# A change to a kernel

A Trainium2 kernel in raw Bass. Each change is traced through the code before it is run; then its result is given, and at the end why.

## The inputs

From the reference program:

~~~python
D_MODEL = 1024
BATCH = 1
SEQ = 1024
DEPTH = 2
CHUNK = 64
N_META = 16
HEAD_DIM = 64
SB_HEADS = D_MODEL // 2 // HEAD_DIM
SWA_Q_HEADS = D_MODEL // 2 // HEAD_DIM
SWA_KV_HEADS = SWA_Q_HEADS // 4
SWA_GROUP = SWA_Q_HEADS // SWA_KV_HEADS
SWA_WINDOW = 128
WINDOW_CHUNKS = SWA_WINDOW // CHUNK
SB_BLOCK = 128
ROPE_THETA = 10000.0
NORM_EPS = 1e-6
SB_WIDTH = SB_HEADS * HEAD_DIM
SWA_Q_WIDTH = SWA_Q_HEADS * HEAD_DIM
SWA_KV_WIDTH = SWA_KV_HEADS * HEAD_DIM
D_MIX = SB_WIDTH + SWA_Q_WIDTH
D_IN = 4 * SB_WIDTH + 2 * SWA_Q_WIDTH + 2 * SWA_KV_WIDTH
kernel_name = "hybrid_stickbreak_swa_sink_meta"
_drawn_inputs = setup_inputs
def setup_inputs(seed: int = 0) -> dict:
    key = jax.random.key(seed)
    ks = jax.random.split(key, 7)
    f32 = jnp.float32
    x = jax.random.normal(ks[0], (BATCH, SEQ, D_MODEL), f32)
    meta_tokens = jax.random.normal(ks[1], (N_META, D_MODEL), f32)
    norm_g = 1.0 + 0.02 * jax.random.normal(ks[2], (DEPTH, D_MODEL), f32)
    w_in = jax.random.normal(ks[3], (DEPTH, D_MODEL, D_IN), f32) * D_MODEL ** -0.5
    w_out = jax.random.normal(ks[4], (DEPTH, D_MIX, D_MODEL), f32) * D_MIX ** -0.5
    sinks = 0.5 * jax.random.normal(ks[5], (DEPTH, SWA_Q_HEADS), f32)
    final_norm_g = 1.0 + 0.02 * jax.random.normal(ks[6], (D_MODEL,), f32)
    return {"x": x, "meta_tokens": meta_tokens, "norm_g": norm_g, "w_in": w_in,
            "w_out": w_out, "sinks": sinks, "final_norm_g": final_norm_g}
def setup_inputs(seed=0):
    import zlib
    import numpy as np
    out = dict(_drawn_inputs(seed))
    spreads = {}
    factors = {'norm_g': 4.528, 'sinks': 64.0, 'final_norm_g': 7.493}
    for name, (base, spread) in spreads.items():
        noise = np.random.default_rng([zlib.crc32(name.encode()), seed]).standard_normal(out[name].shape)
        drawn = base * np.exp(spread * noise) if base else spread * noise
        out[name] = __import__('jax').numpy.asarray(drawn.astype(out[name].dtype))
    for name, factor in factors.items():
        out[name] = (out[name] * factor).astype(out[name].dtype)
    return out
~~~

## The kernel

This version passes the check below. Parts that the changes do not touch are left out, as marked.

~~~python
from contextlib import ExitStack
import numpy as np
import concourse.bass as bass
from concourse import mybir
F32 = mybir.dt.float32
F32R = mybir.dt.float32r
BF16 = mybir.dt.bfloat16
ACT = mybir.ActivationFunctionType
ALU = mybir.AluOpType
AX = mybir.AxisListType
DEPTH, D, SEQ, META = 2, 1024, 1024, 16
L = META + SEQ
HD = 64
PAIRS = 4
KT = D // 128
BLOCKS = 1 + SEQ // 128
# ... lines 17 to 20 left out
CHUNKS = [(0, 352), (352, 344), (696, 344)]
# ... lines 22 to 24 left out
Z_RING, T_RING, PT_RING, O_RING = 2, 2, 5, 2
P_RING = 4
# ... lines 27 to 30 left out
def chunk_of(token):
    return max(c for c in range(3) if CHUNKS[c][0] <= token)
# ... lines 33 to 35 left out
    step = -(-nk // (8 * n)) * 8
    cuts = list(range(0, nk, step)) + [nk]
    return [(cuts[i], cuts[i + 1]) for i in reversed(range(len(cuts) - 1))]
def tile_order():
# ... lines 40 to 43 left out
    order += [("sk", 0, 2560), ("sv", 0, 2688), ("sq", 0, 2048)]
    for s in range(PAIRS):
        order += ([("sq", s + 1, 2048 + 64 * (s + 1))] if s + 1 < PAIRS else []) + [("sg", s, 2816 + 64 * s)]
    return order
ORDER = tile_order()
TILE_OF = {(kind, p): j for j, (kind, p, _) in enumerate(ORDER)}
WEIGHT = dict(Z=1.5, T=0.6, T_meta=0.4, AV=0.6, AV_meta=0.4, SZ=1.0, SD=0.3, ST=0.7, SAV=0.5, gate=0.0)
OUT_ORDER = [0, 2, 1, 3, 4, 5, 6, 7]
def layer_steps():
    def proj(kind, p):
        j = TILE_OF[kind, p]
        return [[("proj", j, c)] for c in range(2)] + [[("proj", j, 2)] + ([("split_w", j + 2)] if j + 2 < TILES else [])]
    def sb_unit(p):
        v, q, k, g = (proj(kind, p) for kind in "vqkg")
        v[2].append(("shift_v", p))
        q[0].append(("turn_v", p, 0))
        q[1] += [("turn_v", p, 1), ("turn_v", p, 2)]
        if p == 0:
            start = [("norm", 1, 0), ("high", 1, 0), ("low", 1, 0)] + v[0] + [("norm", 2, 0)] + g[0]
            start += [("high", 2, 0), ("low", 2, 0)]
            return [start, v[1] + g[1], v[2] + g[2]] + q + k
# ... lines 65 to 80 stand in the diff
        return turn + [waiting.pop(0) for _ in range(len(waiting) - len(value))]
    def sb_attention(p):
        scores = [[("Z", p, b, i) for i in range(len(key_segments(b)))] for b in range(BLOCKS)]
        out = scores[0] + scores[1]
        for b in range(BLOCKS):
# ... lines 86 to 90 left out
            values.append(lagged([("T_meta", p, b)], [("AV_meta", p, b)]))
# ... lines 92 to 95 left out
    def swa_attention(s):
# ... lines 97 to 99 left out
        for b in range(BLOCKS):
            n = s * BLOCKS + b
            if n + 3 < PAIRS * BLOCKS:
                out.append(("SZ",) + divmod(n + 3, BLOCKS))
            out += lagged([("ST", s, b)], [("SAV", s, b)])
            if b == 0 and s:
                out.append(("gate", s - 1))
            if n + 2 < PAIRS * BLOCKS:
                out.append(("SD",) + divmod(n + 2, BLOCKS))
# ... lines 109 to 111 left out
    def merge(weighted, fill):
        total, at, n, out = sum(w for w, _ in weighted), 0.0, 0, []
        for w, step in weighted:
            out.append(step)
# ... lines 116 to 130 left out
    steps.append(("split_mix", KT - 1))
    outs = [(i, c) for i in range(KT - 2) for c in range(3)] + [(i, c) for c in range(3) for i in (KT - 2, KT - 1)]
    waiting_sum = []
    for i, c in outs:
        j = IN_TILES + i
        steps += [("proj", j, c), ("square", i, c)]
        waiting_sum.append(("sum", i, c))
# ... lines 138 to 141 left out
        if c == 2 and j + 2 < TILES:
            steps.append(("split_w", j + 2))
        if (i, c) == (KT - 2, 1):
            steps += [("norm", 0, 1), ("high", 0, 1)]
        if (i, c) == (KT - 1, 1):
            steps.append(("low", 0, 1))
    return steps
STEPS = layer_steps()
def ring_uses():
    proj, z, turn, pt, av = {}, {}, {}, {}, {}
# ... lines 152 to 158 stand in the diff
        if kind == "proj":
            proj[step] = np_
            np_ += 1
            if step[1] >= IN_TILES:
                h_at[step[1] - IN_TILES, step[2]] = len(h_at) + 1
                proj_read.append(("h_ready", len(h_at)))
            else:
                tile, p, _ = ORDER[step[1]]
# ... lines 167 to 177 stand in the diff
            z[step] = nz
            nz += 2
        elif kind == "SZ":
            z[step] = nz
            nz += 1
        elif kind in ("T", "T_meta", "ST", "turn_v", "turn_sv"):
            turn[step] = nt
            nt += 1
            if kind in ("turn_v", "turn_sv"):
                v_parts += 2 if step == ("turn_sv", 4) else 1
                turn_read.append(("v_turned", v_parts))
            else:
                copies += 2 if kind == "ST" and step[2] else 1
                turn_read.append(("pt_in", copies))
                pt_filled.append(copies)
            if kind in ("T", "T_meta", "ST"):
                key = (kind, step[1], step[2], step[4] if kind == "T" else None)
                pt[key + ((step[3],) if kind == "T" else (0,))] = npt
                npt += 1
        elif kind in ("AV", "AV_meta", "SAV"):
            av[step] = nav
            if kind == "AV":
                for h in range(2):
                    pt_left[pt[("T", step[1], step[2], step[3], h)]] = nav
# ... lines 202 to 208 stand in the diff
LAST_BLOCK = [max(b for b in range(BLOCKS) if q_start(b) < a + width) for a, width in CHUNKS]
LAST_TURN = {}
for step_ in STEPS:
# ... lines 212 to 221 left out
    if b == 1:
        return 128, META, 128 + META
    return 128, 64 + META, 192 + META
# ... lines 225 to 231 stand in the diff
    def __init__(self, sem, per_layer, before=0):
        self.sem, self.per_layer, self.before = sem, per_layer, before
    def at(self, l, k):
        return l * self.per_layer + (self.before + k)
class Chain:
    def __init__(self, eng, sem, per_layer):
        self.eng, self.sem, self.per_layer, self.k, self.l = eng, sem, per_layer, 0, 0
    def link(self, ins):
# ... lines 240 to 246 stand in the diff
        def sem(name):
            return ctx.enter_context(nc.semaphore(name))
        X = sb("X", [128, KT, L])
        UH, UL = sb("UH", [128, KT, L], F32R), sb("UL", [128, KT, L], F32R)
        mix = sb("mix", [128, KT, L])
        w_raw = sb("w_raw", [128, 2, KT, 128])
        WH, WL = sb("WH", [128, 2, KT, 128], F32R), sb("WL", [128, 2, KT, 128], F32R)
        vT = sb("vT", [128, L + 1])
        dvT = sb("dvT", [128, L])
        kv_pad = sb("kv_pad", [128, 2, L])
# ... lines 257 to 263 stand in the diff
        windowb = sb("windowb", [128, 704], BF16)
        par = sb("par", [128, 16])
        nsink = sb("nsink", [128, 8])
        eps = sb("eps", [128, 1])
        small = sb("small", [128, P_RING, 16])
        psum = ctx.enter_context(nc.psum_tensor("psum", [128, 8, 512], F32))
        banks = [psum[:, i, :] for i in range(8)]
        proj_bank, z_bank, t_bank, o_bank = banks[0:2], psum[:, 2:4, :], banks[4:6], banks[6:8]
        n = PER_LAYER
        ident_in, consts_in, window_in = sem("ident_in"), sem("consts_in"), sem("window_in")
        x_in = [sem(f"x_in{i}") for i in range(BLOCKS)]
        consts_made, pad_made = sem("consts_made"), sem("pad_made")
# ... lines 276 to 279 left out
        par_in = Tally(sem("par_in"), 16)
        w_landed = [Tally(sem(f"w_landed{i}"), landed(TILES - 2 + i)) for i in range(2)]
        wh_made = Tally(sem("wh_made"), TILES)
        wl_made = Tally(sem("wl_made"), TILES, 2)
        h_ready = Tally(sem("h_ready"), KT * 3, KT * 3)
# ... lines 285 to 291 stand in the diff
        u_scaled = Tally(sem("u_scaled"), 3 * KT)
        uh_made, ul_made_v, ul_made_g = Tally(sem("uh_made"), 6), Tally(sem("ul_made_v"), 3), Tally(sem("ul_made_g"), 3)
        q_in, k_in, v_in = (Tally(sem(s), 3 * PAIRS) for s in ("q_in", "k_in", "v_in"))
# ... lines 295 to 301 stand in the diff
        scanned = [Tally(sem(f"scanned{h}"), SCANS * PAIRS) for h in range(2)]
        pt_in = Tally(sem("pt_in"), n["pt"])
        av_done = Tally(sem("av_done"), n["av"])
        gated = Tally(sem("gated"), PAIRS)
        o_done = Tally(sem("o_done"), 2 * PAIRS * BLOCKS)
        peaked = Tally(sem("peaked"), PAIRS * BLOCKS)
        sink_exp = Tally(sem("sink_exp"), PAIRS * BLOCKS)
        weighed = Tally(sem("weighed"), PAIRS * BLOCKS)
        mh_made, ml_made = Tally(sem("mh_made"), KT), Tally(sem("ml_made"), KT - 1)
# ... lines 311 to 317 stand in the diff
            if j < IN_TILES:
                kind, _, c = ORDER[j]
                if kind in ("sq", "sg"):
                    return [(raw[:, :, 64 * i:64 * i + 64],
                             w_in[bass.ds(l, 1), :, c + 256 * i:c + 256 * i + 64].rearrange("a (k p) n -> p (a k) n", p=128))
                            for i in range(2)]
                return [(raw, w_in[bass.ds(l, 1), :, c:c + 128].rearrange("a (k p) n -> p (a k) n", p=128))]
            c = OUT_ORDER[j - IN_TILES] * 128
            w = w_out[bass.ds(l, 1), :, c:c + 128]
            return [(raw[:, 0:PAIRS, :], w[:, 0:512, :].rearrange("a (k p) n -> p (a k) n", p=128))] + [
                (raw[64 * i:64 * i + 64, PAIRS:KT, :],
                 w[:, 512 + 256 * i:768 + 256 * i, :].rearrange("a (k p) n -> p (a k) n", p=64)) for i in range(2)]
        def weights(p, b, h):
            return X[:, 4 + 2 * ((p * BLOCKS + b) % 2) + h, :]
        def window_weights(s, b):
            turn, w = (s * BLOCKS + b) % P_RING, swa_columns(b)[2]
            start = turn // 2 * (L // 2)
            return X[:, 4 + 2 * (turn % 2):6 + 2 * (turn % 2), start:start + w]
        def chunk_uses(c):
            return slice(CHUNKS[c][0], CHUNKS[c][0] + CHUNKS[c][1])
        def squared_chunk(c):
            if c:
                return mix[:, :, chunk_uses(c)]
            return Vn[:, :, :].rearrange("p a d -> p (a d)")[:, 0:KT * CHUNKS[0][1]].rearrange("p (k n) -> p k n", k=KT)
        def staged_in(b):
            if b == 0:
                return PT[0:META, 3:5, :].rearrange("p a n -> p (a n)")
            return [mix[:, 0, 0:D], mix[:, 1, 0:D], mix[:, 2, 0:D], vT[:, 1:1 + D], kv_pad[:, 0, 0:D],
                    kv_pad[:, 1, 0:D], cosT[:, 0:D], sinT[:, 0:D]][b - 1]
        def staged_out(i):
            return w_raw[:, i, :, :].rearrange("p k n -> p (k n)") if i < 2 else X[:, i, 0:D]
        def out_bank(i, half):
            return banks[(0, 4, 6)[i % 3] + half]
        block = ctx.enter_context(nc.Block())
        @block.sync
        def _(sp):
            sp.dma_start(ident[:], ident_d).then_inc(ident_in, 16)
            for b in range(BLOCKS):
                sp.dma_start(staged_in(b), x[128 * (b - 1):128 * b, :] if b else meta).then_inc(x_in[b], 16)
            with sp.Fori(0, DEPTH) as l:
                def load(j):
                    sp.wait_ge(wl_made.sem, wl_made.at(l, j - 1))
                    sp.sem_inc(passed_sp, 1)
                    for to, source in w_parts(l, j):
                        sp.dma_start(to, source).then_inc(w_landed[j % 2].sem, 16)
                def spill(i):
                    sp.wait_ge(h_ready.sem, h_ready.at(l, H_AT[i, 2] - KT * 3))
                    sp.sem_inc(passed_sp, 1)
                    t = OUT_ORDER[i]
                    sp.dma_start(h_spill[:, t, :], X[:, t, :]).then_inc(spilled.sem, 16)
# ... lines 368 to 374 left out
                sp.sem_inc(passed_sp, 1)
                sp.wait_ge(z_full.sem, z_full.at(l, Z_AT["SZ", PAIRS - 1, 0]))
                sp.sem_inc(passed_sp, 1)
                sp.wait_ge(gated.sem, gated.at(l, PAIRS - 1))
                sp.sem_inc(passed_sp, 1)
                for t in OUT_ORDER[:2]:
                    sp.dma_start(X[:, t, :], h_spill[:, t, :]).then_inc(h_back[t].sem, 16)
                sp.wait_ge(turned.sem, turned.at(l, n["turn"]))
                sp.sem_inc(passed_sp, 1)
                sp.wait_ge(av_done.sem, av_done.at(l, n["av"]))
                sp.sem_inc(passed_sp, 1)
                sp.wait_ge(gated.sem, gated.at(l, PAIRS))
                sp.sem_inc(passed_sp, 1)
                for t in OUT_ORDER[2:]:
                    sp.dma_start(X[:, t, :], h_spill[:, t, :]).then_inc(h_back[t].sem, 16)
# ... lines 390 to 398 left out
        def _(pe):
# ... lines 400 to 421 left out
            with pe.Fori(0, DEPTH) as l:
                def proj_slot(use):
                    if use >= 2:
                        name, k = PROJ_READ[use - 2]
                        pe.wait_ge(readers[name].sem, readers[name].at(l, k))
                    else:
                        pe.wait_ge(h_ready.sem, h_ready.at(l, 0))
                    return proj_bank[use % 2]
                def turn_slot(use):
                    if use >= T_RING:
                        name, k = TURN_READ[use - T_RING]
                        pe.wait_ge(readers[name].sem, readers[name].at(l, k))
                    return t_bank[use % T_RING]
                def project(step):
                    _, j, c = step
# ... lines 437 to 442 left out
                    bank = proj_slot(PROJ_AT[step])
                    width = CHUNKS[c][1]
                    for k in range(KT):
# ... lines 446 to 451 left out
                        for u in (UH, UL):
                            pe.matmul(bank[:, 0:width], WH[:, j % 2, k, :], u[:, k, chunk_uses(c)],
# ... lines 454 to 456 left out
                        if c or j:
                            ins = pe.matmul(bank[:, 0:width], WL[:, j % 2, k, :], UH[:, k, chunk_uses(c)],
                                            start=False, stop=(k == KT - 1))
                    if c == j == 0:
                        pe.wait_ge(wl_made.sem, wl_made.at(l, 1))
                        for k in range(KT):
                            ins = pe.matmul(bank[:, 0:width], WL[:, 0, k, :], UH[:, k, chunk_uses(0)],
                                            start=False, stop=(k == KT - 1))
                    ins.then_inc(proj_full.sem, 1)
                def turn_v(step):
                    _, p, part = step
                    pe.wait_ge(v_shifted.sem, v_shifted.at(l, 2 * p + 2))
                    bank = turn_slot(TURN_AT[step])
                    pe.sem_inc(passed_pe, 1)
                    if part == 2:
                        ins = pe.transpose(bank[0:META, 0:128], dvT[:, 0:META], ident[:])
                    else:
                        for i in range(4):
                            a = META + 128 * (4 * part + i)
                            ins = pe.transpose(bank[:, 128 * i:128 * i + 128], dvT[:, a:a + 128], ident[:])
                    ins.then_inc(turned.sem, 1)
                def turn_sv(step):
                    part = step[1]
                    pe.wait_ge(sv_in.sem, sv_in.at(l, 3))
                    bank = turn_slot(TURN_AT[step])
                    pe.sem_inc(passed_pe, 1)
                    if part < 2:
                        for i in range(4):
                            b = 1 + 4 * part + i
                            a = 1 + q_start(b) - (64 if b > 1 else 0)
                            ins = pe.transpose(bank[:, 128 * i:128 * i + 128], vT[:, a:a + 128], ident[:])
                    elif part < 4:
                        for i, b in enumerate(range(2 + 4 * (part - 2), min(6 + 4 * (part - 2), BLOCKS))):
                            a = 1 + q_start(b) + 64
                            ins = pe.transpose(bank[0:64, 128 * i:128 * i + 128], vT[:, a:a + 64], ident[:])
# ... lines 492 to 505 stand in the diff
                        pe.wait_ge(q_in.sem, q_in.at(l, 3 * p + 3))
                        pe.wait_ge(k_in.sem, k_in.at(l, 3 * p + 3))
                    use, (lo, hi) = Z_AT[step], key_segments(b)[i]
                    for h in range(2):
                        if use + h >= Z_RING:
                            pe.wait_ge(z_read.sem, z_read.at(l, use + h - Z_RING + 1))
                        if b == 0:
                            pe.sem_inc(passed_pe, 1)
                        rows = slice(64 * h, 64 * h + 64)
                        pe.matmul(z_bank[0:n_queries(b), h, 0:hi - lo],
                                  X[rows, p % 2, q_start(b):q_start(b) + n_queries(b)],
                                  X[rows, 2 + p % 2, lo:hi], start=True, stop=True).then_inc(z_full.sem, 1)
                def turn_weights(step):
                    _, p, b, h, tiles = step
                    pe.wait_ge(scanned[h].sem, scanned[h].at(l, scans_until(p, b)))
                    bank, nq = turn_slot(TURN_AT[step]), n_queries(b)
                    for i, t in enumerate(tiles):
                        a = META + 128 * (t - 1)
                        ins = pe.transpose(bank[:, i * nq:(i + 1) * nq], weights(p, b, h)[:, a:a + 128], ident[:])
                    ins.then_inc(turned.sem, 1)
                def turn_meta_weights(step):
                    _, p, b = step
                    for h in range(2):
                        pe.wait_ge(scanned[h].sem, scanned[h].at(l, scans_until(p, b)))
                    bank, nq = turn_slot(TURN_AT[step]), n_queries(b)
                    pe.sem_inc(passed_pe, 1)
                    for h in range(2):
                        ins = pe.transpose(bank[0:META, h * nq:(h + 1) * nq], weights(p, b, h)[0:nq, 0:META],
                                           ident[0:nq, 0:nq])
# ... lines 535 to 539 left out
                def stick_values(step):
                    _, p, b, tiles, first = step
# ... lines 542 to 550 left out
                def stick_meta_values(step):
                    _, p, b = step
# ... lines 553 to 560 left out
                    ins.then_inc(av_done.sem, 1)
                def window_scores(step):
                    _, s, b = step
                    if b == 0:
# ... lines 565 to 572 stand in the diff
                    z = z_bank[:, use % Z_RING, 0:2 * w]
                    q = X[:, s % 2, q_start(b):q_start(b) + nq]
                    if b > 0:
                        pe.matmul(z, identb[:], windowb[:, 0:2 * w] if b == 1 else windowb[:, 288:288 + 2 * w],
                                  start=True, stop=False)
                    for h in range(2):
                        if b > 0:
                            pe.matmul(z[0:nq, h * w:(h + 1) * w - META], q, kv_pad[:, h, band:band + w - META],
                                      start=False, stop=False)
                        ins = pe.matmul(z[0:nq, (h + 1) * w - META:(h + 1) * w], q, kv_pad[:, h, 0:META],
                                        start=(b == 0), stop=(b == 0 or h == 1))
                    ins.then_inc(z_full.sem, 1)
                def window_turn(step):
                    _, s, b = step
                    pe.wait_ge(weighed.sem, weighed.at(l, s * BLOCKS + b + 1))
                    bank, nq, (wa, wb, w) = turn_slot(TURN_AT[step]), n_queries(b), swa_columns(b)
                    pe.sem_inc(passed_pe, 1)
                    for h in range(2):
                        P = window_weights(s, b)[:, h, :]
                        if wa:
                            pe.transpose(bank[:, h * nq:(h + 1) * nq], P[0:nq, 0:128], ident[0:nq, 0:nq])
                        ins = pe.transpose(bank[0:wb, 256 + h * nq:256 + (h + 1) * nq], P[0:nq, wa:w], ident[0:nq, 0:nq])
                    ins.then_inc(turned.sem, 1)
                def window_values(step):
                    _, s, b = step
# ... lines 598 to 602 left out
                    kv = [slice(0, 64), slice(64, 128)]
# ... lines 604 to 613 left out
                for step in STEPS:
                    kind = step[0]
                    if kind == "norm":
                        norm(l, step[1], step[2])
                    elif kind == "proj":
                        project(step)
                    elif kind == "turn_v":
# ... lines 621 to 632 stand in the diff
                        turn_weights(step)
                    elif kind == "T_meta":
                        turn_meta_weights(step)
                    elif kind == "AV":
# ... lines 637 to 647 left out
            for i in range(BLOCKS - 1):
# ... lines 649 to 654 left out
                for half in range(2):
                    for k in range(4):
                        ins = pe.transpose(out_bank(i, half)[:, 128 * k:128 * k + 128], mix[:, 4 * half + k, a:a + 128],
                                           ident[:])
                    ins.then_inc(out_turned, 1)
        @block.scalar
        def _(act):
            def root(l, c, ahead):
# ... lines 663 to 665 left out
                act.activation(PT[:, 0, 0:CHUNKS[c][1]], z_bank[:, c % 2, 0:CHUNKS[c][1]], ACT.Abs_reciprocal_sqrt,
                               bias=eps[:, 0:1]).then_inc(rooted.sem, 1)
            def high(l, c, ahead):
                for i in range(2):
                    act.wait_ge(u_scaled.sem, u_scaled.at(l, KT * (c + 3 * ahead) + 4 * (i + 1)))
                    act.activation(UH[:, 4 * i:4 * i + 4, chunk_uses(c)], mix[:, 4 * i:4 * i + 4, chunk_uses(c)],
                                   ACT.Copy).then_inc(uh_made.sem, 1)
            act.dma_start(par[:], params[0]).then_inc(par_in.sem, 16)
            act.wait_ge(consts_made, 4)
            for use in range(0, 2 * BLOCKS, 2):
                b, nq = use // 2, n_queries(use // 2)
                act.wait_ge(in_turned, use + 1)
                act.activation(X[:, 0:4, q_start(b):q_start(b) + nq],
# ... lines 679 to 684 left out
                if b in LAST_BLOCK:
                    c = LAST_BLOCK.index(b)
                    act.wait_ge(in_copied_a, b + 1)
# ... lines 688 to 694 stand in the diff
                    _, i, c = step
                    if i == c == 0:
                        act.wait_ge(ml_made.sem, ml_made.at(l, KT - 1))
                        act.wait_ge(ml_last.sem, ml_last.at(l, 1))
                        act.dma_start(par[:], params[bass.ds(l + 1, 1), :, :].rearrange("a p n -> p (a n)"))\
                            .then_inc(par_in.sem, 16)
                    act.wait_ge(h_ready.sem, h_ready.at(l, H_AT[i, c]))
                    t = OUT_ORDER[i]
                    act.activation(mix[:, t, chunk_uses(c)], X[:, t, chunk_uses(c)], ACT.Square).then_inc(squared.sem, 1)
                def project(step):
                    _, j, c = step
                    if j >= IN_TILES:
                        return
                    kind, p, _ = ORDER[j]
                    use, width = PROJ_AT[step], CHUNKS[c][1]
                    src = proj_bank[use % 2][:, 0:width]
                    if kind == "k":
                        return
                    act.wait_ge(proj_full.sem, proj_full.at(l, use + 1))
                    if kind == "v":
                        if c == 0 and p > 0:
                            act.wait_ge(v_shifted.sem, v_shifted.at(l, 2 * p))
                        ins = act.activation(vT[:, 1 + CHUNKS[c][0]:1 + CHUNKS[c][0] + width], src, ACT.Copy)
                        ins.then_inc(v_in.sem, 1)
                    elif kind == "q":
# ... lines 720 to 723 left out
                        ins = act.activation(X[:, p % 2, chunk_uses(c)], src, ACT.Copy)
                        ins.then_inc(q_in.sem, 1)
                    elif kind == "g":
                        ins = act.activation(mix[:, p, chunk_uses(c)], src, ACT.Sigmoid)
                        ins.then_inc(g_act.sem, 1)
                        return
                    elif kind == "sg":
# ... lines 731 to 734 left out
                        ins = act.activation(X[:, 2 + p % 2, chunk_uses(c)], src, ACT.Tanh, scale=0.5)
                        ins.then_inc(g_act.sem, 1)
                        return
                    elif kind == "sk":
                        act.wait_ge(v_shifted.sem, v_shifted.at(l, 2 * PAIRS))
# ... lines 740 to 746 stand in the diff
                        before = ("Z", PAIRS - 1, 0, 0) if p == 0 else ("SZ", 0, 0) if p == 1 else ("SZ", p - 1, 0)
                        act.wait_ge(z_full.sem, z_full.at(l, Z_AT[before]))
                        ins = act.activation(X[:, p % 2, chunk_uses(c)], src, ACT.Copy)
                        ins.then_inc(sq_in.sem, 1)
                def turn_v(step):
                    _, p, part = step
# ... lines 753 to 763 left out
                def turn_sv(step):
                    part = step[1]
                    use = TURN_AT[step]
                    bank = t_bank[use % T_RING]
# ... lines 768 to 770 left out
                    if part < 2:
                        ins = act.activation(Vn[:, V_A + 4 * part:V_A + 4 * part + 4, :],
                                             bank[:, :].rearrange("k (i d) -> k i d", d=128), ACT.Copy)
                    elif part < 4:
                        count = 4 if part == 2 else 3
                        ins = act.activation(Vn[0:64, V_B + 4 * (part - 2):V_B + 4 * (part - 2) + count, :],
                                             bank[0:64, 0:128 * count].rearrange("k (i d) -> k i d", d=128), ACT.Copy)
                    else:
                        act.activation(Vn[0:META, V_META, :], bank[0:META, 0:128], ACT.Copy).then_inc(v_turned.sem, 1)
                        ins = act.activation(Vn[64:64 + META, V_B:V_B + 7, :],
                                             bank[0:META, 0:128].unsqueeze(1).to_broadcast([META, 7, 128]), ACT.Copy)
                    ins.then_inc(v_turned.sem, 1)
                def stick_scores(step):
                    _, p, b, i = step
# ... lines 785 to 794 left out
                def copy_turned(step, key, parts):
# ... lines 796 to 799 left out
                    for rows, a, width in parts:
                        act.activation(PT[0:rows, slot % PT_RING, a:a + width],
                                       t_bank[use % T_RING][0:rows, a:a + width], ACT.Copy).then_inc(pt_in.sem, 1)
                def window_scores(step):
                    _, s, b = step
# ... lines 805 to 815 left out
                def split_mix(e):
                    if e == 0:
                        act.wait_ge(proj_full.sem, proj_full.at(l, PROJ_AT["proj", IN_TILES - 1, 2] + 1))
# ... lines 819 to 822 left out
                for step in STEPS:
# ... lines 824 to 838 left out
                    elif kind == "T":
                        _, p, b, h, tiles = step
                        copy_turned(step, ("T", p, b, tiles, h), [(128, 0, len(tiles) * n_queries(b))])
                    elif kind == "T_meta":
                        _, p, b = step
# ... lines 844 to 846 left out
                    elif kind == "ST":
                        _, s, b = step
# ... lines 849 to 855 left out
            for i in range(BLOCKS - 1):
                if i == 2:
                    act.wait_ge(u_scaled.sem, u_scaled.at(DEPTH, 3 * KT))
                for half in range(2 if i < OUT_BY_ACT else 1):
                    act.wait_ge(out_turned, 2 * i + half + 1)
# ... lines 861 to 863 left out
        def _(dve):
            dve.memset(ones[:], 1.0).then_inc(consts_made, 1)
            dve.memset(vT[:, 0:1], 0.0).then_inc(consts_made, 1)
            dve.memset(eps[:], D * EPS).then_inc(consts_made, 1)
            dve.wait_ge(ident_in, 16)
            dve.tensor_copy(identb[:], ident[:]).then_inc(consts_made, 1)
            def norm(l, c, ahead):
                width = CHUNKS[c][1]
                if c == 0:
                    dve.wait_ge(par_in.sem, par_in.at(l, 16 + 16 * ahead))
                    dve.tensor_scalar(nsink[:], par[:, 8:16], -1.0, None, ALU.mult).then_inc(refined.sem, 1)
# ... lines 875 to 891 left out
            def low(l, c, ahead):
                dve.wait_ge(uh_made.sem, uh_made.at(l, 2 * (c + 1) + 6 * ahead))
                dve.wait_ge(u_scaled.sem, u_scaled.at(l, KT * (c + 1 + 3 * ahead)))
                dve.tensor_tensor(UL[:, 4:8, chunk_uses(c)], mix[:, 4:8, chunk_uses(c)],
                                  UH[:, 4:8, chunk_uses(c)].bitcast(F32), ALU.subtract).then_inc(ul_made_v.sem, 1)
# ... lines 897 to 916 left out
            dve.memset(small[0:1, 0, 0:1], 0.0).then_inc(h_ready.sem, KT * 3)
            sum_input(2)
            with dve.Fori(0, DEPTH) as l:
                chain = Chain(dve, dve_order, DVE_LINKS)
                chain.l = l
                link = chain.link
                def split_w(j):
                    dve.wait_ge(w_landed[j % 2].sem, w_landed[j % 2].at(l, landed(j)))
                    if j >= 2:
                        dve.wait_ge(proj_full.sem, proj_full.at(l, PROJ_AT["proj", j - 2, 2] + 1))
                    dve.wait_ge(wl_made.sem, wl_made.at(l, j - 1))
                    dve.tensor_copy(WH[:, j % 2, :, :], w_raw[:, j % 2, :, :]).then_inc(wh_made.sem, 1)
                def sum_squares(step):
                    _, i, c = step
# ... lines 931 to 936 left out
                    dve.tensor_tensor(dvT[:, chunk_uses(c)], before, mix[:, OUT_ORDER[i], chunk_uses(c)], ALU.add)\
                        .then_inc(summed.sem, 1)
                def project(step):
                    _, j, c = step
                    use, width = PROJ_AT[step], CHUNKS[c][1]
                    src = proj_bank[use % 2][:, 0:width]
                    if j >= IN_TILES:
                        t = OUT_ORDER[j - IN_TILES]
                        dve.wait_ge(proj_full.sem, proj_full.at(l, use + 1))
                        dve.wait_ge(h_back[t].sem, h_back[t].at(l, 16))
                        dve.tensor_tensor(X[:, t, chunk_uses(c)], src, X[:, t, chunk_uses(c)], ALU.add)\
                            .then_inc(h_ready.sem, 1)
                        return
                    kind, p, _ = ORDER[j]
                    if kind == "k":
                        dve.wait_ge(proj_full.sem, proj_full.at(l, use + 1))
# ... lines 953 to 956 left out
                        ins = dve.tensor_copy(X[:, 2 + p % 2, chunk_uses(c)], src)
                        ins.then_inc(k_in.sem, 1)
                    elif kind in ("g", "sg"):
                        dve.wait_ge(g_act.sem, g_act.at(l, 3 * (p if kind == "g" else PAIRS + p) + c + 1))
                        gate = mix[:, p, chunk_uses(c)] if kind == "g" else X[:, 2 + p % 2, chunk_uses(c)]
                        if kind == "g":
                            ins = dve.tensor_tensor(gate, src, gate, ALU.mult)
                        else:
                            ins = dve.scalar_tensor_tensor(out=gate, in0=gate, scalar=1.0, in1=src,
                                                           op0=ALU.add, op1=ALU.mult)
                        ins.then_inc(g_in.sem, 1)
                def shift_v(p):
                    dve.wait_ge(v_in.sem, v_in.at(l, 3 * p + 3))
                    if p:
                        dve.wait_ge(turned.sem, turned.at(l, TURN_AT["turn_v", p - 1, 2] + 1))
                    if p >= 2:
                        dve.wait_ge(o_done.sem, o_done.at(l, (p - 1) * BLOCKS))
# ... lines 974 to 996 stand in the diff
                        down = P[0:nq, hi - 1:(lo - 1 if lo else None):-1]
                        if i == 0:
                            top = 512 if b else 384 + META
                            edge = stick[0:nq, top - 1:top - 1 - (hi - lo):-1]
                            ins = dve.tensor_tensor_scan(down, down, edge, 1.0, ALU.mult, ALU.max)
                        else:
                            dve.wait_ge(scanned[h].sem, scanned[h].at(l, Z_AT[step] // 2))
                            ins = dve.tensor_tensor_scan(down, down, down, P[0:nq, hi:hi + 1], ALU.mult, ALU.bypass)
                        ins.then_inc(scanned[h].sem, 1)
                def stick_out(step):
                    _, p, b = step
# ... lines 1008 to 1014 left out
                    dve.scalar_tensor_tensor(out=gated, in0=o, scalar=v_end[:, p % 2, b:b + 1], in1=gated,
                                             op0=ALU.add, op1=ALU.mult).then_inc(o_done.sem, 1)
                def window_peak(step):
                    _, s, b = step
# ... lines 1019 to 1023 left out
                    link(dve.tensor_reduce(m[:, 0:2], scores, AX.X, ALU.max))
                    link(dve.scalar_tensor_tensor(out=m[:, 2:4], in0=m[:, 0:2], scalar=-SCALE, in1=sink,
                                                  op0=ALU.mult, op1=ALU.min))
                    dve.tensor_tensor(m[:, 4:6], m[:, 2:4], sink, ALU.subtract).then_inc(peaked.sem, 1)
                def window_weigh(step):
                    _, s, b = step
# ... lines 1030 to 1033 left out
                    link(dve.tensor_tensor(m[:, 10:12], m[:, 6:8], m[:, 8:10], ALU.add))
                    link(dve.reciprocal(m[:, 12:14], m[:, 10:12]))
                    P = window_weights(s, b)[0:nq]
                    dve.tensor_tensor(P, P, m[:, 12:14].unsqueeze(2).to_broadcast([nq, 2, w]), ALU.mult)\
                        .then_inc(weighed.sem, 1)
                def window_out(step):
                    _, s, b = step
# ... lines 1041 to 1044 left out
                def gate_window(s):
# ... lines 1046 to 1048 left out
                    dve.scalar_tensor_tensor(out=o, in0=o, scalar=0.5, in1=X[:, 2 + s % 2, :],
                                             op0=ALU.mult, op1=ALU.mult).then_inc(gated.sem, 1)
# ... lines 1051 to 1059 left out
                for step in STEPS:
# ... lines 1061 to 1067 left out
                    elif kind == "sum":
                        sum_squares(step)
                    elif kind == "proj":
                        project(step)
# ... lines 1072 to 1084 stand in the diff
                        stick_out(step)
                    elif kind == "SZ":
                        window_peak(step)
# ... lines 1088 to 1095 left out
                assert chain.k == DVE_LINKS, f"dve links {chain.k}"
# ... lines 1097 to 1103 left out
        def _(pool):
            pool.memset(windowb[:, 0:1], 0.0).then_inc(wl_made.sem, 2)
            pool.wait_ge(wl_made.sem, 2)
            pool.dma_start(windowb[:], window_d).then_inc(window_in, 16)
            pool.wait_ge(window_in, 16)
            def low(l, c, ahead):
                pool.wait_ge(uh_made.sem, uh_made.at(l, 2 * c + 1 + 6 * ahead))
                pool.wait_ge(u_scaled.sem, u_scaled.at(l, KT * (c + 3 * ahead) + 4))
                pool.tensor_tensor(UL[:, 0:4, chunk_uses(c)], mix[:, 0:4, chunk_uses(c)],
                                   UH[:, 0:4, chunk_uses(c)].bitcast(F32), ALU.subtract).then_inc(ul_made_g.sem, 1)
            low(0, 0, 0)
            pool.wait_ge(in_turned, 2 * BLOCKS)
            pool.memset(kv_pad[:], 0.0).then_inc(pad_made, 1)
# ... lines 1117 to 1130 left out
                                           WH[:, j % 2, :, :].bitcast(F32), ALU.subtract).then_inc(wl_made.sem, 1)
def kernel(x, meta_tokens, norm_g, w_in, w_out, sinks, final_norm_g):
    import concourse.bacc as bacc
    from concourse.bass_utils import run_bass_kernel_spmd
# ... lines 1135 to 1147 stand in the diff
    first[:64, 64:128] = MASKED
    later[:64, 128:192] = MASKED
    later[64:, 0:64] = MASKED
    window = np.concatenate([first, first, later, later], axis=1)
    arrays = {
        "x": np.asarray(x).reshape(SEQ, D),
        "meta": np.asarray(meta_tokens),
        "params": np.concatenate([
            np.concatenate([np.asarray(norm_g), np.asarray(final_norm_g)[None]]).reshape(DEPTH + 1, KT, 128).transpose(0, 2, 1),
# ... lines 1157 to 1163 stand in the diff
    aps = [nc.dram_tensor("in_" + k, a.shape, F32, kind="ExternalInput").ap() for k, a in arrays.items()]
    out = nc.dram_tensor("out", (SEQ, D), F32, kind="ExternalOutput").ap()
    spill = nc.dram_tensor("h_spill", (128, KT, L), F32, kind="Internal").ap()
    build(nc, *aps, out, spill)
    r = run_bass_kernel_spmd(nc, [{"in_" + k: a for k, a in arrays.items()}], core_ids=[0])
    return r.results[0]["out"].reshape(1, SEQ, D)
~~~

## The check

Each version is built for the chip and then run in the instruction-level simulator with its race detector on. The run must end, and the outputs must be finite and agree with the reference within bounds. A version can fail by a data race, a semaphore race, a deadlock, NaN or inf, wrong values, a read of memory that it has not written, or a refusal by the build. The simulator fills memory that was never written with NaN and refuses most reads of bytes that still belong to an earlier tile.

## Change 1, to the kernel above

~~~diff
--- before.py
+++ after.py
@@ -65,16 +65,23 @@
         return v + q + k + g
     def swa_start():
         k, v, q = proj("sk", 0), proj("sv", 0), proj("sq", 0)
-        v[0].insert(0, ("rope_k",))
+        k[1].append(("rope_k", 0))
+        k[2].append(("rope_k", 1))
+        v[0].insert(0, ("rope_k", 2))
+        q[1].append(("rope_q", 0, 0))
+        q[2].append(("rope_q", 0, 1))
         q[0] += [("turn_sv", 0), ("turn_sv", 1)]
         q[1] += [("turn_sv", 2), ("turn_sv", 3), ("turn_sv", 4)]
-        return k + v + q + [[("rope_q", 0)]]
+        return k + v + q + [[("rope_q", 0, 2)]]
     def swa_unit(s):
         g = proj("sg", s)
         if s + 1 == PAIRS:
             return g + [[("split_mix", e)] for e in range(KT - 1)]
-        g[0].insert(0, ("rope_q", s + 1))
-        return proj("sq", s + 1) + g
+        q = proj("sq", s + 1)
+        q[1].append(("rope_q", s + 1, 0))
+        q[2].append(("rope_q", s + 1, 1))
+        g[0].insert(0, ("rope_q", s + 1, 2))
+        return q + g
     def lagged(turn, value):
         for step in value:
             waiting.append(step)
@@ -152,7 +159,7 @@
     np_, nz, nt, npt, nav = 0, 0, 0, 0, 0
     pt_left = {}
     proj_read, turn_read, pt_filled = [], [], []
-    rotated, copies, v_parts = 0, 0, 0
+    copies, v_parts = 0, 0
     h_at, sum_at = {}, {}
     for step in STEPS:
         kind = step[0]
@@ -167,11 +174,6 @@
                 e = p + PAIRS if tile == "sg" else p
                 name = "g_in" if tile in ("g", "sg") else tile + "_in"
                 proj_read.append((name, 3 * e + step[2] + 1))
-        elif kind in ("rope_k", "rope_q"):
-            proj[step] = np_
-            np_ += 3
-            proj_read += [("rot_read", rotated + c + 1) for c in range(3)]
-            rotated += 3
         elif kind == "sum":
             sum_at[step[1:]] = len(sum_at) + 1
         elif kind == "Z":
@@ -202,7 +204,7 @@
             else:
                 pt_left[pt[("T_meta" if kind == "AV_meta" else "ST", step[1], step[2], None, 0)]] = nav
             nav += 1
-    totals = dict(proj=np_, z=nz, turn=nt, pt=copies, av=nav, rot=rotated)
+    totals = dict(proj=np_, z=nz, turn=nt, pt=copies, av=nav)
     return proj, z, turn, pt, av, pt_left, proj_read, turn_read, pt_filled, h_at, sum_at, totals
 (PROJ_AT, Z_AT, TURN_AT, PT_AT, AV_AT, PT_LEFT, PROJ_READ, TURN_READ, PT_FILLED, H_AT, SUM_AT,
  PER_LAYER) = ring_uses()
@@ -225,7 +227,7 @@
 OUT_BY_ACT = 4
 OUT_COPIES = [(i + 1 + min(i + 1, OUT_BY_ACT), max(0, i + 1 - OUT_BY_ACT)) for i in range(BLOCKS - 1)]
 V_A, V_META, V_B = 0, 8, 18
-DVE_LINKS = (1 + PAIRS) + 4 * PAIRS * BLOCKS
+DVE_LINKS = 3 * (1 + PAIRS) + 4 * PAIRS * BLOCKS
 def landed(j):
     return sum(16 * (3 if i >= IN_TILES else 2 if ORDER[i][0] in ("sq", "sg") else 1) for i in range(j % 2, j + 1, 2))
 class Tally:
@@ -240,7 +242,7 @@
         ins.then_inc(self.sem, 1)
         self.k += 1
         self.eng.wait_ge(self.sem, self.l * self.per_layer + self.k)
-def build(nc, x, meta, params, w_in, w_out, ident_d, rot_d, rope_d, stick_d, window_d, out, h_spill):
+def build(nc, x, meta, params, w_in, w_out, ident_d, rope_d, stick_d, window_d, out, h_spill):
     with ExitStack() as ctx:
         def sb(name, shape, dt=F32):
             return ctx.enter_context(nc.sbuf_tensor(name, shape, dt))
@@ -257,7 +259,7 @@
         Vn = sb("Vn", [128, 25, 128])
         PT = sb("PT", [128, PT_RING, 512])
         v_end = sb("v_end", [128, 2, BLOCKS])
-        ident, rot, ones = sb("ident", [128, 128]), sb("rot", [128, 128]), sb("ones", [128, 128])
+        ident, ones = sb("ident", [128, 128]), sb("ones", [128, 128])
         identb = sb("identb", [128, 128], BF16)
         cosT, sinT = sb("cosT", [128, L]), sb("sinT", [128, L])
         stick = sb("stick", [128, 512])
@@ -285,7 +287,6 @@
         spilled = Tally(sem("spilled"), 16 * KT)
         h_back = [Tally(sem(f"h_back{t}"), 16) for t in range(KT)]
         proj_full = Tally(sem("proj_full"), n["proj"])
-        rot_read = Tally(sem("rot_read"), n["rot"])
         squared, summed = Tally(sem("squared"), 3 * KT), Tally(sem("summed"), len(SUM_AT), len(SUM_AT))
         norm_full, rooted = Tally(sem("norm_full"), 3), Tally(sem("rooted"), 3)
         refined = Tally(sem("refined"), 1 + 3 * 3)
@@ -295,7 +296,7 @@
         g_act, g_in = (Tally(sem(s), 6 * PAIRS) for s in ("g_act", "g_in"))
         v_shifted = Tally(sem("v_shifted"), 2 * PAIRS)
         sk_in, sv_in, sq_in = Tally(sem("sk_in"), 3), Tally(sem("sv_in"), 3), Tally(sem("sq_in"), 3 * PAIRS)
-        sk_roped, sq_roped = Tally(sem("sk_roped"), 2), Tally(sem("sq_roped"), PAIRS)
+        sk_roped, sq_roped = Tally(sem("sk_roped"), 6), Tally(sem("sq_roped"), 3 * PAIRS)
         turned = Tally(sem("turned"), n["turn"])
         v_turned = Tally(sem("v_turned"), 3 * PAIRS + 6)
         z_full, z_read = Tally(sem("z_full"), n["z"]), Tally(sem("z_read"), n["z"])
@@ -311,7 +312,7 @@
         ml_last = Tally(sem("ml_last"), 1)
         dve_order = sem("dve_order")
         passed_sp, passed_pe = sem("passed_sp"), sem("passed_pe")
-        readers = dict(rot_read=rot_read, h_ready=h_ready, q_in=q_in, k_in=k_in, v_in=v_in,
+        readers = dict(h_ready=h_ready, q_in=q_in, k_in=k_in, v_in=v_in,
                        g_in=g_in, sk_in=sk_in, sv_in=sv_in, sq_in=sq_in, v_turned=v_turned, pt_in=pt_in)
         def w_parts(l, j):
             raw = w_raw[:, j % 2, :, :]
@@ -492,14 +493,6 @@
                     else:
                         ins = pe.transpose(bank[0:META, 0:128], vT[:, 1:1 + META], ident[:])
                     ins.then_inc(turned.sem, 1)
-                def rope(step, raw, ready, k):
-                    use = PROJ_AT[step]
-                    pe.wait_ge(ready.sem, ready.at(l, k))
-                    pe.sem_inc(passed_pe, 1)
-                    for c in range(3):
-                        bank = proj_slot(use + c)
-                        pe.matmul(bank[:, 0:CHUNKS[c][1]], rot[:], raw(c), start=True, stop=True)\
-                            .then_inc(proj_full.sem, 1)
                 def stick_scores(step):
                     _, p, b, i = step
                     if b == 0:
@@ -565,8 +558,8 @@
                         if s == 0:
                             pe.wait_ge(window_in, 16)
                             pe.wait_ge(pad_made, 1)
-                        pe.wait_ge(sq_roped.sem, sq_roped.at(l, s + 1))
-                        pe.wait_ge(sk_roped.sem, sk_roped.at(l, 2))
+                        pe.wait_ge(sq_roped.sem, sq_roped.at(l, 3 * s + 3))
+                        pe.wait_ge(sk_roped.sem, sk_roped.at(l, 6))
                     use, nq, w = Z_AT[step], n_queries(b), swa_columns(b)[2]
                     band = q_start(b) - (64 if b > 1 else 0)
                     pe.wait_ge(z_read.sem, z_read.at(l, use - Z_RING + 1))
@@ -621,12 +614,6 @@
                         turn_v(step)
                     elif kind == "turn_sv":
                         turn_sv(step)
-                    elif kind == "rope_k":
-                        pe.wait_ge(consts_in, 16 * 4)
-                        rope(step, lambda c: vT[:, 1 + CHUNKS[c][0]:1 + CHUNKS[c][0] + CHUNKS[c][1]], sk_in, 3)
-                    elif kind == "rope_q":
-                        s = step[1]
-                        rope(step, lambda c, s=s: X[:, s % 2, chunk_uses(c)], sq_in, 3 * s + 3)
                     elif kind == "Z":
                         stick_scores(step)
                     elif kind == "T":
@@ -688,7 +675,7 @@
                     act.wait_ge(in_copied_v, b + 1)
                     act.activation(squared_chunk(c), X[:, :, chunk_uses(c)], ACT.Square).then_inc(in_squared, 1)
             act.wait_ge(in_turned, 2 * BLOCKS)
-            for table, source in ((rot, rot_d), (stick, stick_d), (cosT, rope_d[0]), (sinT, rope_d[1])):
+            for table, source in ((stick, stick_d), (cosT, rope_d[0]), (sinT, rope_d[1])):
                 act.dma_start(table[:], source).then_inc(consts_in, 16)
             with act.Fori(0, DEPTH) as l:
                 def square(step):
@@ -740,7 +727,7 @@
                         ins = act.activation(vT[:, 1 + CHUNKS[c][0]:1 + CHUNKS[c][0] + width], src, ACT.Copy)
                         ins.then_inc(sk_in.sem, 1)
                     elif kind == "sv":
-                        act.wait_ge(sk_roped.sem, sk_roped.at(l, 2))
+                        act.wait_ge(sk_roped.sem, sk_roped.at(l, 6))
                         ins = act.activation(vT[:, 1 + CHUNKS[c][0]:1 + CHUNKS[c][0] + width], src, ACT.Copy)
                         ins.then_inc(sv_in.sem, 1)
                     elif kind == "sq":
@@ -974,23 +961,21 @@
                     dve.tensor_copy(v_end[:, p % 2, :], vT[:, META:META + 128 * (BLOCKS - 1) + 1:128])\
                         .then_inc(v_shifted.sem, 1)
                     dve.tensor_tensor(dvT[:, :], vT[:, 0:L], vT[:, 1:L + 1], ALU.subtract).then_inc(v_shifted.sem, 1)
-                def rope(step, raw, ready, k, outs, done):
-                    dve.wait_ge(ready.sem, ready.at(l, k))
+                def rope(c, raw, outs, done):
                     dve.wait_ge(turned.sem, turned.at(l, TURN_AT["turn_v", PAIRS - 1, 2] + 1))
-                    use = PROJ_AT[step]
-                    for c in range(3):
-                        dve.wait_ge(proj_full.sem, proj_full.at(l, use + c + 1))
-                        dve.tensor_tensor(dvT[:, chunk_uses(c)], proj_bank[(use + c) % 2][:, 0:CHUNKS[c][1]],
-                                          sinT[:, chunk_uses(c)], ALU.mult).then_inc(rot_read.sem, 1)
-                    dve.wait_ge(rot_read.sem, rot_read.at(l, PROJ_READ[use + 2][1]))
-                    link(dve.tensor_tensor(raw, raw, cosT[:, :], ALU.mult))
-                    for out_rows, rows, dst in outs:
-                        dve.tensor_tensor(dst[out_rows, :], raw[rows, :], dvT[rows, :], ALU.add).then_inc(done.sem, 1)
+                    for a in range(0, 128, HD // 2):
+                        other = a ^ (HD // 2)
+                        dve.tensor_tensor(dvT[a:a + HD // 2, chunk_uses(c)], raw[other:other + HD // 2, :],
+                                          sinT[other:other + HD // 2, chunk_uses(c)], ALU.mult)
+                    link(dve.tensor_tensor(raw, raw, cosT[:, chunk_uses(c)], ALU.mult))
+                    for rows, dst in outs:
+                        dve.tensor_tensor(dst[rows, :], raw[rows, :], dvT[rows, chunk_uses(c)], ALU.add)\
+                            .then_inc(done.sem, 1)
                 def stick_scan(step):
                     _, p, b, i = step
                     use, nq, (lo, hi) = Z_AT[step], n_queries(b), key_segments(b)[i]
                     if p == b == 0:
-                        dve.wait_ge(consts_in, 16 * 4)
+                        dve.wait_ge(consts_in, 16 * 3)
                     for h in range(2):
                         dve.wait_ge(z_read.sem, z_read.at(l, use + h + 1))
                         P = weights(p, b, h)
@@ -1072,13 +1057,16 @@
                     elif kind == "shift_v":
                         shift_v(step[1])
                     elif kind == "rope_k":
-                        lo_, hi_ = slice(0, 64), slice(64, 128)
-                        dve.wait_ge(pad_made, 1)
-                        rope(step, vT[:, 1:L + 1], sk_in, 3,
-                             [(lo_, lo_, kv_pad[:, 0, :]), (hi_, hi_, kv_pad[:, 1, :])], sk_roped)
+                        c = step[1]
+                        dve.wait_ge(sk_in.sem, sk_in.at(l, c + 1))
+                        if c == 0:
+                            dve.wait_ge(pad_made, 1)
+                        rope(c, vT[:, 1 + CHUNKS[c][0]:1 + CHUNKS[c][0] + CHUNKS[c][1]],
+                             [(slice(64 * h, 64 * h + 64), kv_pad[:, h, chunk_uses(c)]) for h in range(2)], sk_roped)
                     elif kind == "rope_q":
-                        s = step[1]
-                        rope(step, X[:, s % 2, :], sq_in, 3 * s + 3, [(slice(0, 128), slice(0, 128), X[:, s % 2, :])], sq_roped)
+                        _, s, c = step
+                        dve.wait_ge(sq_in.sem, sq_in.at(l, 3 * s + c + 1))
+                        rope(c, X[:, s % 2, chunk_uses(c)], [(slice(0, 128), X[:, s % 2, chunk_uses(c)])], sq_roped)
                     elif kind == "Z":
                         stick_scan(step)
                     elif kind == "AV_meta":
@@ -1135,13 +1123,8 @@
     half = HD // 2
     inv = np.power(np.float32(10000.0), -np.arange(half, dtype=np.float32) / np.float32(half)).astype(np.float32)
     ang = (np.arange(L, dtype=np.float32)[None, :] * inv[:, None]).astype(np.float32)
-    rope_tables = np.stack([np.tile(np.cos(ang), (4, 1)), np.tile(np.sin(ang), (4, 1))]).astype(np.float32)
+    rope_tables = np.stack([np.tile(np.cos(ang), (4, 1)), np.tile(np.concatenate([np.sin(ang), -np.sin(ang)]), (2, 1))]).astype(np.float32)
     ident = np.eye(128, dtype=np.float32)
-    rot = np.zeros((128, 128), np.float32)
-    for h in range(2):
-        for d in range(half):
-            rot[64 * h + d + half, 64 * h + d] = -1.0
-            rot[64 * h + d, 64 * h + d + half] = 1.0
     stick = np.zeros((128, 512), np.float32)
     stick[:, 384:] = np.triu(np.ones((128, 128), np.float32))
     first, later = np.zeros((128, 144), np.float32), np.zeros((128, 208), np.float32)
@@ -1157,7 +1140,7 @@
             np.broadcast_to(np.concatenate([np.asarray(sinks), np.zeros((1, 8), np.float32)])[:, None, :],
                             (DEPTH + 1, 128, 8))], axis=2),
         "w_in": np.asarray(w_in), "w_out": np.asarray(w_out),
-        "ident": ident, "rot": rot, "rope": rope_tables, "stick": stick, "window": window,
+        "ident": ident, "rope": rope_tables, "stick": stick, "window": window,
     }
     arrays = {k: np.ascontiguousarray(a) for k, a in arrays.items()}
     nc = bacc.Bacc("TRN2", target_bir_lowering=False, num_devices=1)
~~~

### Trace

1. Hunks in order.
- `swa_start`, `swa_unit`: each rope step becomes three, one per chunk.
- `ring_uses`: rope no longer takes `proj` slots; `rotated` and `totals["rot"]` go.
- `DVE_LINKS`: `3 * (1 + PAIRS) + 4 * PAIRS * BLOCKS`.
- `build` signature, the `rot` tile, the `rot_read` semaphore and its `readers` entry go.
- `sk_roped` becomes 6 per layer, `sq_roped` 3 * PAIRS; waits in `window_scores` and in ACT "sv" follow.
- PE `rope` and its dispatch go, with waits on `consts_in`, `sk_in`, `sq_in`.
- ACT loads three tables instead of four; the DVE wait becomes `16 * 3`.
- DVE `rope` works on one chunk: four 32-row multiplies into `dvT`, an in-place cosine multiply, then adds.
- Host: signed sine table, no `rot` array.

2. Signs. The old matmul gave out[d] = -raw[d+32] and out[d+32] = raw[d], from `rot[64*h+d+half, 64*h+d] = -1.0` and the +1 entry. New loop: a = 0, 32, 64, 96 and `a ^ 32` = 32, 0, 96, 64. For a = 0, dvT[0:32] = raw[32:64] * sinT[32:64]. The table is `concatenate([sin, -sin])` tiled twice, so rows 32:64 hold -sin: -raw[d+32]*sin. For a = 32, raw[0:32] * +sin. Rows 64:128 repeat this. Frequency index is d in both halves. The values equal the old ones.

3. Operand legality. Each multiply has both SBUF inputs starting at `other`, so in the same quadrant; the hang condition the Trainium skill gives for two SBUF inputs starting in different quadrants is not met. Output starts at another 32-multiple, with 32 rows, fp32. Does moving lanes between input and output start partitions appear as legal? The ACT copy from `bank[0:META,...]` into `Vn[64:64 + META,...]` does it on ACT; the skill's VectorE model has separate start quadrants R and W, held when changed, which presupposes them differing. For `kv_pad` adds, rows 0:64 and 64:128 match on all operands.

4. Same-engine hazards inside one rope call. The four multiplies write `dvT` without an increment; then `link(dve.tensor_tensor(raw, raw, cosT...))`, then adds read `dvT` and `raw`. Can an add read stale `dvT`? `link` makes DVE wait until the cosine multiply has completed. The skill describes VectorE's queue as strict FIFO, and says an intervening DVE op or a semaphore removes the stale read; here both stand between the last `dvT` writer and the add. An in-place write to `raw` follows the four reads of `raw` in the same queue, and writes trail earlier reads. Closed, subject to completion on the Vector engine being in order, which that FIFO wording supports.

5. Chain count. rope_k: 3 links. rope_q: s = 0..3, three each, 12. Sum 15 = 3 * 5. With 144 others the assertion total is 159. The `self.l * per_layer + k` values stay consistent.

6. Semaphore counts. rope_k has two outs per chunk: 2, 4, 6, so `sk_roped.at(l, 6)` is met after chunk 2. rope_q has one out: 3s+1, 3s+2, 3s+3; `window_scores` waits 3s+3; totals per layer 6 and 12 match the Tallies.

7. Ready waits. DVE waits `sk_in` at c+1; ACT increments `sk_in` per chunk after writing `vT[:, 1+CHUNKS[c][0]:...]`. Chunk 0 is columns 1..352, chunk 1 353..696, chunk 2 697..1040: ACT writing chunk 1 while DVE rotates chunk 0 is disjoint. For q, `3*s + c + 1` matches `sq_in` order: s = 2, c = 1 gives 8. Chunks of `X[:, s%2]` are likewise disjoint.

8. Overwrites. ACT "sv" rewrites `vT` only after `sk_roped` 6, the last add. `dvT` is read by PE in `turn_v`; rope keeps the wait on `TURN_AT["turn_v", PAIRS - 1, 2] + 1`. Between ropes `dvT` is only touched by DVE itself. ACT "sq" waits on `z_full` for `before` prior to overwriting `X[:, p%2]`; for p = 2 that is SZ(1,0), issued after all SZ of s = 0 on PE. The removed PE reads of `raw` only take a reader away.

9. Deadlock. rope_k 0 sits at the end of k[1], after the step with ("proj", sk, 0) and its ACT copy. That copy waits for `v_shifted` 2*PAIRS, raised by an earlier DVE step. rope_k 2 stands before proj sv chunk 0, whose ACT copy waits `sk_roped` 6: DVE reaches it without needing sv. rope_q(s+1, 0) needs sq chunk 0, which waits for the scores before SZ(s,0), steps of an earlier unit. The last q part stands exactly where the old rope_q stood, ahead of SZ(s+1,0). No cycle.

10. PE bank rotation. With rope gone, `np_`, `proj_read` and `use % 2` shift together: `proj` steps append exactly one read each, so `PROJ_READ[use - 2]` names the previous reader of the same bank. ACT and DVE index the bank through `PROJ_AT` too. `rot_read` is no longer looked up, because no entry carries that name.

11. Removed waits. PE's `consts_in` wait protected `rot` only in the printed code; `ident` has its own semaphore. DVE's `consts_in` wait at Z(0,0) covers `sinT` and `cosT` before any rope, with 3 * 16 = 48 raised by exactly three DMAs. The first `kv_pad` write still waits `pad_made`, at c == 0. Other `consts_in` waits, if any, would be in unprinted lines.

12. Names and arguments. The dict order ident, rope, stick, window matches the new `build` signature after w_out. `c` and `s` assigned in the DVE dispatch are not read by the nested functions, which take their own parameters. `rope_d[0]` and `[1]` still stand for cosine and sine. SBUF shrinks by 512 bytes per partition.

13. Forecast. The riskiest new access is the add reading `dvT` written by four multiplies that raise nothing; the `link` wait on the later cosine multiply in the same in-order queue closes it. Every count, sign and slot index agrees. The forecast is that the version passes.

Verdict before the run: it passes the check (chance of passing: 86 in 100).

### Result

The version failed with a data race.

~~~text
RaceCondition: Single-core race (core 0)
WRITE(vT) without proper synchronization with prior op READ(vT) which is DVE instruction #229, but this WRITE is only synchronized with DVE instructions through #224.
Prior Instruction I-10507 : DVE TensorTensor wait:S[turned]>=R[DVE_tmp_10504] out=[dt.float32@dvT_set:[[1040, 32], [1, 352]]] in=[dt.float32@vT_set+33313:[[1041, 32], [1, 352]], dt.float32@sinT_set+33280:[[1040, 32], [1, 352]]] op=AluOpType.mult 
Current Instruction I-10511 : DVE TensorTensor out=[dt.float32@vT_set+1:[[1041, 128], [1, 352]]] in=[dt.float32@vT_set+1:[[1041, 128], [1, 352]], dt.float32@cosT_set:[[1040, 128], [1, 352]]] op=AluOpType.mult  update:S[dve_order]++1
~~~

## Trying a fix

I-10511 is chunk 0's in-place cosine multiply, writing `vT` columns 1 to 352. I-10507, DVE instruction #229, is the first sine multiply: it reads 32 of those rows and writes `dvT` rows 0 to 31. DVE is synchronized only through #224, so #229 is not covered. The new loop in `rope` gives its four multiplies no increment, and the `link` comes after the conflicting write. Step 4 let queue order close this pair. The adds' reads of `dvT` depend on the same four writers. A repair that keeps the cosine multiply in place has to supply a completion wait or an explicit drain that covers every reader of `raw` before the cosine write. Linking each multiply covers `vT` and `X` alike. The count becomes 5 links times 3 chunks times 5 rotations, 75, plus 144: 219.

~~~diff
--- before.py
+++ after.py
@@ -228,5 +228,5 @@
 OUT_COPIES = [(i + 1 + min(i + 1, OUT_BY_ACT), max(0, i + 1 - OUT_BY_ACT)) for i in range(BLOCKS - 1)]
 V_A, V_META, V_B = 0, 8, 18
-DVE_LINKS = 3 * (1 + PAIRS) + 4 * PAIRS * BLOCKS
+DVE_LINKS = 15 * (1 + PAIRS) + 4 * PAIRS * BLOCKS
 def landed(j):
     return sum(16 * (3 if i >= IN_TILES else 2 if ORDER[i][0] in ("sq", "sg") else 1) for i in range(j % 2, j + 1, 2))
@@ -966,6 +966,6 @@
                     for a in range(0, 128, HD // 2):
                         other = a ^ (HD // 2)
-                        dve.tensor_tensor(dvT[a:a + HD // 2, chunk_uses(c)], raw[other:other + HD // 2, :],
-                                          sinT[other:other + HD // 2, chunk_uses(c)], ALU.mult)
+                        link(dve.tensor_tensor(dvT[a:a + HD // 2, chunk_uses(c)], raw[other:other + HD // 2, :],
+                                               sinT[other:other + HD // 2, chunk_uses(c)], ALU.mult))
                     link(dve.tensor_tensor(raw, raw, cosT[:, chunk_uses(c)], ALU.mult))
                     for rows, dst in outs:
~~~

Each sine multiply now completes before the next DVE instruction, so the cosine write follows all reads of `raw` and the adds follow all writes of `dvT`. The assertion should meet 219 links per layer. Reuse of `dvT` by a later rotation is ordered through `sk_roped`, then ACT and `sq_in`, or through `sq_roped`, then PE and `z_full`. No storage is added. The remaining risk is a second race hidden behind this one, perhaps involving removed PE ordering or unprinted lines. Chance of passing: 84 in 100.

The patched version passed the check.

The pass confirms that completion waits before the cosine write and a count of 219 satisfy the check; the patched version was not run on a chip. It cures the reported race but adds more order than needed: the waits between the four multiplies part instructions that write disjoint rows of `dvT` and only read `raw`. The rest of the change stays.

## Why change 1 failed

The rule, from the message, is that for the checker DVE's queue order does not order a write after an earlier read; a completion wait, direct or through another engine, or an explicit drain must stand between them. Before the change the sine multiplies read `proj_bank`. PE was the reader of `raw`, and DVE waited on `proj_full` before overwriting it.

On a chip, the Trainium skill's VectorE model holds an instruction whose output starts in another quadrant than the last output: the a = 96 multiply ends in quadrant 3, the cosine multiply starts in quadrant 0. By that model, not run on a chip, only the checker objects.

The trace in hindsight. Step 4 went wrong: "An in-place write to `raw` follows the four reads of `raw` in the same queue, and writes trail earlier reads." It took FIFO issue as completion order and rested on no printed wait. It examined the read of `dvT` against the later `link`, and closed the write-after-read in a clause.

The printed code showed the author's habit of waiting on DVE's own work: `Chain.link` ends in `self.eng.wait_ge`, `stick_scan` waits on `scanned[h]` before a scan that continues an earlier one, and the removed rope waited on `rot_read` before the cosine multiply. The patched version follows that habit.

Step 13 ranked the `dvT` add as the riskiest access; the cosine write was. The signs, chunk offsets and semaphore counts of steps 2, 6 and 7 hold.

To carry over. When a change makes one VectorE instruction read a buffer that a later one overwrites, look for a completion wait between the two, direct or through another engine, or an explicit drain; a `link` placed on the writer comes too late for the checker.
